# A change to a kernel

A Trainium2 kernel in Tile. Each change is traced through the code before it is run; then its result is given, and at the end why.

## The inputs

From the reference program:

~~~python
D_MODEL = 1024
BATCH = 1
SEQ = 256
DEPTH = 2
HEAD_DIM = 64
N_HEADS_MIX = 4
W_MIX = N_HEADS_MIX * HEAD_DIM
N_MIXERS = 4
QBLK = 128
ROPE_THETA = 500000.0
ROPE_DIMS = HEAD_DIM // 4
EPS = 1e-6
NEG = -1e30
BIG = 1e30
NSA_CMP_LEN = 32
NSA_CMP_STRIDE = 16
NSA_CMP_HIDDEN = 2 * HEAD_DIM
NSA_SEL_LEN = 64
NSA_TOPN = 16
NSA_WINDOW = 512
DIL_CONFIGS = ((128, 1), (512, 4), (2048, 16))
FOX_BIAS_INIT = 2.0
D_FF = 2816
N_EXPERTS = 8
TOP_K = 2
N_DENSE_LAYERS = (DEPTH + 1) // 2
N_MOE_LAYERS = DEPTH // 2
IN_SIZES = (W_MIX, 6 * HEAD_DIM, 3 * N_HEADS_MIX, 3 * W_MIX, 3 * W_MIX, 3 * W_MIX, N_HEADS_MIX, N_MIXERS * D_MODEL)
IN_COLS = sum(IN_SIZES)
POS_OFFSET_MAX = 4096
kernel_name = 'hybrid_nsa_dilated_stickbreak_fox_moe'
~~~

The reference program's inputs, by name, type and shape:

~~~text
x: float32 [1, 256, 1024]
c: float32 [1, 1024]
positions: int32 [1, 256]
w_ada: float32 [2, 1024, 6144]
b_ada: float32 [2, 6144]
norm_mix: float32 [2, 1024]
norm_ffn: float32 [2, 1024]
w_in: float32 [2, 1024, 7056]
qk_gain: float32 [2, 8, 64]
nsa_pe_k: float32 [2, 32, 64]
nsa_pe_v: float32 [2, 32, 64]
nsa_ck_w1: float32 [2, 2048, 128]
nsa_ck_w2: float32 [2, 128, 64]
nsa_cv_w1: float32 [2, 2048, 128]
nsa_cv_w2: float32 [2, 128, 64]
fox_bias: float32 [2, 4]
w_branch: float32 [2, 4, 256, 1024]
w_out: float32 [2, 1024, 1024]
ffn_w1: float32 [1, 1024, 2816]
ffn_w3: float32 [1, 1024, 2816]
ffn_w2: float32 [1, 2816, 1024]
router_w: float32 [1, 1024, 8]
moe_w1: float32 [1, 8, 1024, 2816]
moe_w3: float32 [1, 8, 1024, 2816]
moe_w2: float32 [1, 8, 2816, 1024]
~~~

## The kernel

This version passes the check below. Parts that the changes do not touch are left out, as marked.

~~~python
import math
from collections import deque
from contextlib import ExitStack
import numpy as np
import concourse.bass as bass
import concourse.tile as tile
from concourse import mybir
from concourse._compat import with_exitstack
F32 = mybir.dt.float32
F32R = mybir.dt.float32r
I32 = mybir.dt.int32
U32 = mybir.dt.uint32
AF = mybir.ActivationFunctionType
OP = mybir.AluOpType
AX = mybir.AxisListType
PSUM = bass.MemoryType.PSUM
P = 128
D = 1024
S = 256
L = 2
KD = D // P
NH = 4
DH = 64
# ... lines 24 to 27 left out
NEG = -1e30
# ... lines 29 to 64 left out
NQK = 1472
# ... lines 66 to 76 left out
def _consts():
# ... lines 78 to 95 left out
    cm = np.full((P, 2, 32), NEG)
# ... lines 97 to 107 left out
class Stream:
# ... lines 109 to 121 left out
        self.at = {p: i for i, p in enumerate(self.pieces)}
# ... lines 123 to 175 left out
    def _release(self, key):
        _, _, slot, free = self.loaded.pop(key)
# ... lines 178 to 222 left out
class Clock:
# ... lines 224 to 227 left out
        self.tiles = {}
# ... lines 229 to 233 left out
    def box(ap):
        q = ap.ap
        p0 = ap.start_partition()
        row = q[0][0] or 1
# ... lines 238 to 244 left out
    def tile(self, ap):
        n = ap.name
        if n not in self.tiles:
            acc = {}
            t = ap.tensor
            tag = getattr(t, "tag", None)
            if tag is not None:
                h = self.bufs.setdefault(tag, [])
                k = t.tag_meta.bufs
                if len(h) >= k:
                    acc[(0, P, 0, 1 << 30, None, True)] = max(self.tiles[h[-k]].values(), default=0.0)
                h.append(n)
            self.tiles[n] = acc
        return self.tiles[n]
# ... lines 259 to 279 left out
        for (b, recs, wr), bank in zip(accs, banks):
# ... lines 281 to 317 left out
                self.clk.note(self.name, op, o, i, "tile_position" in kw)
            return r
        return call
class Weave:
# ... lines 322 to 326 left out
        self.bank = None
    def add(self, gen, first=False):
# ... lines 329 to 332 left out
    def _step(self, th, force=False):
        gen, ready, wait = th
        t = self.clk.t
        if wait is not None and wait != "sync":
# ... lines 337 to 396 left out
def trunk(ctx, tc, A):
    nc = tc.nc
    clk = Clock(nc)
    pe, dv, sc, gp, sy = clk.pe, clk.dv, clk.sc, clk.gp, clk.sy
# ... lines 401 to 406 left out
    psx = ctx.enter_context(tc.tile_pool(name="psx", bufs=3, space=PSUM))
    psm = ctx.enter_context(tc.tile_pool(name="psm", bufs=2, space=PSUM))
    pst = ctx.enter_context(tc.tile_pool(name="pst", bufs=2, space=PSUM))
    psa = ctx.enter_context(tc.tile_pool(name="psa", bufs=1, space=PSUM))
    def bank(pool, name, tag):
        return pool.tile([P, 512], F32, name=name, tag=tag)
    px = lambda name: bank(psx, name, "x")
# ... lines 414 to 416 left out
    wv.bank = (pt("t0").tensor.tag, 2)
    pa = lambda name: bank(psa, name, "a")
# ... lines 419 to 425 left out
    def ada_ap(key):
        _, l, s, j = key
# ... lines 428 to 479 left out
    kp = kc.enter_context(tc.tile_pool(name="mixc", bufs=1))
    cstm = kp.tile([P, NCST2 - NCST0], F32, name="cstm")
    posi = kp.tile([P, 2], I32, name="posi")
    pe_t = kp.tile([P, L, 2, 16], F32, name="pe_t")
    cw2 = kp.tile([P, L, 2, DH], F32, name="cw2")
    foxb = kp.tile([P, L, NH], F32, name="foxb")
    cos = kp.tile([P, 2, 8], F32, name="cos")
    sin = kp.tile([P, 2, 8], F32, name="sin")
# ... lines 488 to 493 left out
    st.lane("aux")[1].append((wpool, "aux"))
# ... lines 495 to 504 left out
    def C(n, a=0, b=None):
        o, w = CST[n]
        t = cst
        if o >= NCST0:
            t, o = cstm, o - NCST0
        return t[:, o + a:o + (w if b is None else b)]
    ident = C("ident")
    idr = cpool.tile([P, P], F32R, name="idr")
    def rsqrt(y, t, a):
        dv.tensor_scalar(t.bitcast(I32), a.bitcast(I32), 1, None, op0=OP.logical_shift_right)
        dv.tensor_scalar(y.bitcast(I32), t.bitcast(I32), -1.0, float(0x5F3759DF), op0=OP.mult, op1=OP.add)
        for _ in range(3):
# ... lines 517 to 524 left out
    sc.activation(cact, cT, AF.Tanh, scale=0.5)
    dv.scalar_tensor_tensor(cact, cact, 1.0, cT, op0=OP.add, op1=OP.mult)
    dv.tensor_scalar(cact, cact, 0.5, None, op0=OP.mult)
    mod = {}
    def ada_mm(out, w, kk, start, stop):
        for g in range(4):
            pe.matmul(out[32 * g:32 * (g + 1), :], cact[:, kk:kk + 1].to_broadcast([P, 32]),
                      w[:, g * 256:(g + 1) * 256], start=start, stop=stop, tile_position=(0, 32 * g))
# ... lines 533 to 544 left out
    def warm(n):
        if n:
            ps = pm(f"warm{len(warms)}")
            warms.append(ps)
            for _ in range(n):
                pe.matmul(ps[:, 0:P], ident, ident, start=True, stop=True)
    warms = []
    def ada_cols(q, fill=lambda: warm(WARM[0])):
        ps = pa(f"ada0{q}")
        for s in (1, 0):
            w = st.raw(("adac", s, q)).rearrange("p (k n) -> p k n", k=KD)
            for k in range(2):
                for g in range(4):
                    pe.matmul(ps[32 * g:32 * (g + 1), s * S:(s + 1) * S],
                              cact[:, 2 * g + k:2 * g + k + 1].to_broadcast([P, 32]), w[:, 2 * g + k, :],
                              start=k == 0, stop=k == 1, tile_position=(0, 32 * g))
            st.raw_done(("adac", s, q))
        row = sm.tile([P, D], F32, name=f"adarow{q}", tag="adarow", bufs=1)[:, q % 2 * 512:(q % 2 + 1) * 512]
        dv.tensor_copy(row, ps)
        fill()
        ps = pt(f"adas{q}")
        for b in range(4):
            pe.matmul(ps[:, b:b + 1], row[:, b * P:(b + 1) * P], C("sel", 0, 1), start=True, stop=True)
        dv.tensor_tensor(mod0[:, :, 2 * q:2 * q + 2], ps[:, 0:4].rearrange("p (s b) -> p s b", s=2),
                         bada[:, 0, 0:2 * KD].rearrange("p (s d) -> p s d", s=2)[:, :, 2 * q:2 * q + 2], op=OP.add)
    def ada_thread(ls, step):
# ... lines 571 to 576 left out
        for l, s in ls:
# ... lines 578 to 595 left out
            for g in range(4):
                pe.matmul(ps[32 * g:32 * (g + 1), 0:256], C("ones", 0, 32), acc[:, g * 256:(g + 1) * 256], start=True,
                          stop=True, tile_position=(0, 32 * g))
# ... lines 599 to 602 left out
    class Gap:
# ... lines 604 to 609 left out
        def fill(self, n=1):
            for _ in range(n):
                if self.j == 0:
                    self.ps = px(f"adag{self.l}{self.s}")
# ... lines 614 to 628 left out
    def rope_tables():
# ... lines 630 to 632 left out
        dv.tensor_tensor(ang, pf[:, :, None].to_broadcast([P, 2, 8]),
                         C("inv")[:, None, :].to_broadcast([P, 2, 8]), op=OP.mult)
# ... lines 635 to 639 left out
        for bits in (6, 15, 24, None):
            cpart = np.float32(rest if bits is None else math.floor(rest * 2 ** bits) / 2 ** bits)
# ... lines 642 to 654 left out
    class Norm:
# ... lines 656 to 658 left out
        def feed(self, dp):
            sq = sm.tile([P, 512], F32, name=f"sq{self.tag}{dp}", tag="sq", bufs=3)
            sc.activation(sq, xT[:, 2 * dp:2 * dp + 2, :].rearrange("p a t -> p (a t)"), AF.Square)
            if dp == 1:
                gp.tensor_tensor(self.sq[0], self.sq[0], sq, op=OP.add)
            else:
                self.sq.append(sq)
            if dp == 3:
                self.ps = pm(f"nps{self.tag}")
                for n, sq in enumerate(self.sq):
                    for a in range(2):
                        for i in range(2):
                            pe.matmul(self.ps[:, i:i + 1], sq[:, a * S + i * P:a * S + (i + 1) * P], C("ones", 0, 1),
                                      start=(n + a + i == 0), stop=(n + a + i == 4))
        def feed_all(self):
# ... lines 674 to 683 left out
            for i in range(2):
                pe.matmul(self.ps[:, i:i + 1], sq[0][:, i * P:(i + 1) * P], C("ones", 0, 1), start=True, stop=True)
        def stats(self, fill=lambda: None):
# ... lines 687 to 693 left out
            for _ in range(3):
                for i in range(2):
                    c = slice(i, i + 1)
                    dv.scalar_tensor_tensor(t[:, c], y[:, c], m[:, c], y[:, c], op0=OP.mult, op1=OP.mult)
                for i in range(2):
                    c = slice(i, i + 1)
# ... lines 700 to 702 left out
            for i in range(2):
                pe.matmul(self.rb[:, i * P:(i + 1) * P], y[:, i:i + 1].to_broadcast([P, P]), ident, start=True,
                          stop=True)
        def tiles(self, ds, l, which, each=None):
            s = 0 if which == 0 else 3
            g1 = sm.tile([P, KD], F32, name="g1", tag="g1")
            c = slice(ds[0], ds[-1] + 1)
# ... lines 710 to 713 left out
            def first(d):
# ... lines 715 to 718 left out
                if d in on_pool:
                    sc.activation(u, u, AF.Identity, bias=sh[:, d:d + 1])
                    sc.activation(hh[:, d, :], u, AF.Copy)
# ... lines 722 to 724 left out
            for d in ds:
                if d + 1 in ds:
                    first(d + 1)
                if d in on_pool:
                    gp.tensor_tensor(hl[:, d, :], us[d], hh[:, d, :].bitcast(F32), op=OP.subtract)
# ... lines 730 to 732 left out
                if each is not None:
# ... lines 734 to 743 left out
    def tok_part(ps, w, h, ks, n=256):
# ... lines 745 to 750 left out
    def feat_chunk(key, ps):
        for h, w in enumerate(st.halves(key)):
# ... lines 753 to 755 left out
    def tok_chunk(key, ps, n):
        for h, w in enumerate(st.halves(key)):
# ... lines 758 to 760 left out
    def acc_chunk(key, ps4, xh, xl, first, then=None, mid=None):
# ... lines 762 to 764 left out
        if then is None:
            for h, (wh, wl) in enumerate(st.halves(key)):
                for d in range(KD):
                    part(h, d, wh, wl, False)
                if h == 0 and mid is not None:
# ... lines 770 to 775 left out
                    for d in (2 * dp, 2 * dp + 1):
                        part(h, d, *w01[h], h == 1 and d % 2 == 1)
                then(dp)
    def mixer(l, mb, mp, pre):
        qk = mp.tile([P, 2, NQK], F32, name="qk")
        vt = mp.tile([P, 2, NV], F32, name="vt")
# ... lines 782 to 791 stand in the diff
        g3 = gate.rearrange("p i (h g) -> p i h g", g=3)
        G, oT, TP, cm = {}, {}, {}, {}
        done = {}
        has = lambda *ks: (lambda: max(done[k] for k in ks) if all(k in done for k in ks) else False)
        def mark(k):
            done[k] = max(clk.t["dv"], clk.t["sc"]) + clk.HOP
        rx, rP, rT, rO = Ring(3, "cbdsw"), Ring(2, "cbdsw"), Ring(2, "cbdsw"), Ring(2, "cbda")
        rq0, rq1 = Ring(1, "cd"), Ring(1, "ba")
        def evac_tok(ps, c0, n):
            v = ps.rearrange("p (i n) -> p i n", i=2)
            a, b = c0, c0 + n
            if a < NQK:
                e = min(b, NQK)
                sc.activation(qk[:, :, a:e], v[:, :, 0:e - a], AF.Copy)
                sq = mp.tile([P, 2, 256], F32, name="qsq", tag="t2k", bufs=2)
                sc.activation(sq[:, :, 0:e - a], qk[:, :, a:e], AF.Square)
                dv.reduce_sum(ss[:, :, a // DH:e // DH],
                              sq[:, :, 0:e - a].rearrange("p i (h d) -> p i h d", d=DH), axis=AX.X)
            if b > NQK:
                s0 = max(a, NQK)
                sc.activation(vt[:, :, s0 - NQK:b - NQK], v[:, :, s0 - a:b - a], AF.Copy)
        def norm_heads(h0, h1, rows):
            n = h1 - h0
            a = mp.tile([P, 2, 8], F32, name="ha", tag="ha", bufs=2)
            y = mp.tile([P, 2, 8], F32, name="hy", tag="hy", bufs=2)
            t = mp.tile([P, 2, 8], F32, name="ht", tag="ht", bufs=2)
            av, yv, tv = a[:, :, 0:n], y[:, :, 0:n], t[:, :, 0:n]
            dv.tensor_scalar(av, ss[:, :, h0:h1], 1.0 / DH, EPS, op0=OP.mult, op1=OP.add)
            rsqrt(yv, tv, av)
            yield
            q = qk[:, :, h0 * DH:h1 * DH].rearrange("p i (h d) -> p i h d", d=DH)
            dv.tensor_tensor(q, q, yv[:, :, :, None].to_broadcast([P, 2, n, DH]), op=OP.mult)
            yield
            for (r0, r1, gi) in rows:
                q = qk[:, :, r0 * DH:r1 * DH].rearrange("p i (h d) -> p i h d", d=DH)
                dv.tensor_tensor(q, q, gain[:, gi:gi + 1, :][:, None].to_broadcast([P, 2, r1 - r0, DH]), op=OP.mult)
                yield
        def rope(h0, h1):
            n = h1 - h0
            v = qk[:, :, h0 * DH:h1 * DH].rearrange("p i (h d) -> p i h d", d=DH)
            x1, x2 = v[:, :, :, 0:8], v[:, :, :, 8:16]
            ts = mp.tile([P, 512], F32, name="rp", tag="t2k", bufs=2).rearrange("p (j i h d) -> p j i h d", j=4, i=2, h=8)
            t = [ts[:, j, :, 0:n, :] for j in range(4)]
            cb = cos[:, :, None, :].to_broadcast([P, 2, n, 8])
            sb = sin[:, :, None, :].to_broadcast([P, 2, n, 8])
# ... lines 837 to 844 left out
        def transp(name, srcs, tag):
            n = len(srcs)
            ps = pt("ps" + name)
            for j, f in enumerate(srcs):
                for i in range(2):
                    pe.transpose(ps[:, j * S + i * P:j * S + (i + 1) * P], f(i), ident)
            t = mp.tile([P, n, S], F32, name=name, tag=tag)
# ... lines 852 to 868 stand in the diff
        def part(src, c0, n):
            return lambda i: src[:, i, c0:c0 + n]
        def pair(c0):
            return part(qk, c0, P)
        def flip_twice(out, src):
            for j in range(2):
                pe.matmul(out[j * DH:(j + 1) * DH, :], src, ident, start=True, stop=True, tile_position=(0, j * DH))
        def scores(name, q, k, kshared=None):
            tk = [None]
# ... lines 878 to 891 stand in the diff
            if out is None:
                kp = [None]
                yield lambda: rP.take(1, kp, name)
                Pm = mp.tile([P, 1552], F32, name="P" + name, tag="Pm", bufs=2)
                p0 = Pm[:, 0:512].rearrange("p (h k) -> p h k", h=NH)
                p1 = Pm[:, 512:1536].rearrange("p (h k) -> p h k", h=NH)
            else:
                out, kp = out
                p0, p1 = out[:, :, 0:P], out[:, :, P:384]
            mx = mp.tile([P, 8], F32, name="mx", tag="mx", bufs=2)
            su = mp.tile([P, 8], F32, name="su", tag="su", bufs=2)
            def exps(i, p, hs):
                for h in hs:
                    j = i * 4 + h
                    sc.activation(p[:, h, :], p[:, h, :], AF.Exp, bias=mx[:, j:j + 1], accum_out=su[:, j:j + 1])
            dv.scalar_tensor_tensor(p0, s0.rearrange("p (h k) -> p h k", h=NH), 0.125, m0, op0=OP.mult, op1=OP.add)
            dv.tensor_reduce(mx[:, 0:4], p0, axis=AX.X, op=OP.max, negate=True)
            yield
# ... lines 910 to 923 stand in the diff
                s2 = su.rearrange("p (i h) -> p i h", i=2)
                dv.tensor_tensor(s2, s2, gate, op=OP.mult)
            dv.tensor_tensor(p0, p0, su[:, 0:4][:, :, None].to_broadcast([P, NH, P]), op=OP.mult)
            yield
            for a in range(2):
                pp = p1[:, 2 * a:2 * a + 2, :]
                dv.tensor_tensor(pp, pp, su[:, 4 + 2 * a:6 + 2 * a][:, :, None].to_broadcast([P, 2, S]), op=OP.mult)
                yield
            cm["P" + name] = (p0, p1, kp)
        def stick(name):
            s0, s1, tk = cm.pop("S" + name)
            ku, kp = [None], [None]
            both = [None]
            yield lambda: rP.take(2, both, name)
            ku[0], kp[0] = both[0][:1], both[0][1:]
            U = mp.tile([P, 1552], F32, name="U" + name, tag="Pm", bufs=2)
            Pm = mp.tile([P, 1552], F32, name="P" + name, tag="Pm", bufs=2)
            t0 = Pm[:, 0:512].rearrange("p (h k) -> p h k", h=NH)
            t1 = Pm[:, 512:1536].rearrange("p (h k) -> p h k", h=NH)
            u0 = U[:, 0:516].rearrange("p (h k) -> p h k", h=NH)
            u1 = U[:, 516:1544].rearrange("p (h k) -> p h k", h=NH)
            gp.memset(u0[:, :, P:P + 1], 1.0)
            gp.memset(u1[:, :, S:S + 1], 1.0)
# ... lines 947 to 953 stand in the diff
            zb = C("zero", 0, 1)
            for t, u, w in ((t0, u0, P), (t1, u1, S)):
                dv.tensor_scalar(u[:, :, 0:w], t, -0.5, 0.5, op0=OP.mult, op1=OP.add)
                dv.tensor_tensor(u[:, :, w - P:w], u[:, :, w - P:w], Mb, op=OP.max)
                yield
                for h in range(NH):
                    dv.tensor_tensor_scan(u[:, h, 0:w][:, ::-1], u[:, h, 0:w][:, ::-1], zb.to_broadcast([P, w]), 1.0,
# ... lines 961 to 963 left out
                for a in range(2):
                    hs = slice(2 * a, 2 * a + 2)
# ... lines 966 to 968 left out
            cm["P" + name] = (t0, t1, kp)
        def pT(name):
            p0, p1, kp = cm.pop("P" + name)
            kt = [None]
            yield lambda: rT.take(1, kt, name)
            yield "sync"
            t = mp.tile([P, 1536], F32, name="T" + name, tag="PT", bufs=2)
            for a in range(2):
                ps = pt(f"t{name}{a}")
                for b in range(2):
                    h = 2 * a + b
                    pe.transpose(ps[:, b * S:b * S + P], p0[:, h, :], ident)
                    pe.transpose(ps[:, b * S + P:b * S + S], p1[:, h, 0:P], ident)
                sc.activation(t[:, a * 512:(a + 1) * 512], ps, AF.Copy)
                yield
            ps = pt(f"t{name}2")
            for h in range(NH):
                pe.transpose(ps[:, h * P:(h + 1) * P], p1[:, h, P:S], ident)
            sc.activation(t[:, 1024:1536], ps, AF.Copy)
            rP.give(kp)
            yield
            cm["T" + name] = (t[:, 0:1024].rearrange("p (h q) -> p h q", h=NH),
                              t[:, 1024:1536].rearrange("p (h q) -> p h q", h=NH), kt)
        def pv(mi, name, parts, extra=None):
            ko_ = [None]
# ... lines 994 to 1015 stand in the diff
            ol = mb.tile([P, 512], F32R, name="ol" + name, tag="ol", bufs=2)
            sc.activation(oh, ps, AF.Copy)
            dv.tensor_tensor(ol, ps, oh.bitcast(F32), op=OP.subtract)
            oT[mi] = (oh, ol, ko_)
            yield
        def compress_in():
            yield "sync"
            ps = pt("cin")
            for n, f in enumerate((part(qk, C_KC, DH), part(vt, V_VC, DH))):
                for i in range(2):
                    flip_twice(ps[:, (2 * n + i) * P:(2 * n + i + 1) * P], f(i))
            for kv in range(2):
                blk = mp.tile([P, 512], F32, name=f"blk{kv}", tag=f"blk{kv}").rearrange("p (j c) -> p j c", j=16)
                gp.memset(blk, 0.0)
                v = ps[:, kv * S:(kv + 1) * S].rearrange("p (c j r) -> p c j r", c=16, j=8)
                for par in range(2):
                    r = slice(par * DH, (par + 1) * DH)
                    for jh in range(2):
                        dv.tensor_tensor(blk[r, jh * 8:jh * 8 + 8, 0:15],
                                         v[r, jh:jh + 15, :, par].rearrange("p c j -> p j c"),
                                         pe_t[r, l, kv, jh * 8:jh * 8 + 8][:, :, None].to_broadcast([DH, 8, 15]),
                                         op=OP.add)
                cm[("blk", kv)] = blk
            yield
        def compress_hidden(kv):
            w = st.raw(("cw", l, kv)).rearrange("p (j n) -> p j n", j=16)
            blk = cm[("blk", kv)]
            ps = pt(f"ch{kv}")
            for r in range(4):
                for g in range(4):
                    j = 4 * r + g
                    pe.matmul(ps[32 * g:32 * (g + 1), 0:P], blk[:, j, :], w[:, j, :], start=(r == 0), stop=(r == 3),
                              tile_position=(0, 32 * g))
            st.raw_done(("cw", l, kv))
            t = mp.tile([P, P], F32, name=f"chs{kv}", tag="chs", bufs=2)
            dv.tensor_copy(t, ps[:, 0:P])
            cm[("hid", kv)] = t
        def compress_out():
            ps = pt("ch2")
            for kv in range(2):
                pe.matmul(ps[:, kv * 32:(kv + 1) * 32], cm[("hid", kv)], C("sel"), start=True, stop=True)
            x = mp.tile([P, 64], F32, name="gx", tag="gx", bufs=1)
            y = mp.tile([P, 64], F32, name="gy", tag="gy", bufs=1)
# ... lines 1059 to 1063 left out
            sc.activation(y, y, AF.Tanh, scale=math.sqrt(2 / math.pi))
            yield
            dv.scalar_tensor_tensor(y, y, 1.0, x, op0=OP.add, op1=OP.mult)
            gb = mp.tile([P, 6, 32], F32, name="gb")
            dv.tensor_scalar(gb[:, 0, :], y[:, 0:32], 0.5, None, op0=OP.mult)
            dv.tensor_scalar(gb[:, 2:6, :], y[:, 32:64][:, None, :].to_broadcast([P, 4, 32]), 0.5, None, op0=OP.mult)
            w2d = mp.tile([P, 2, DH], F32, name="w2d")
            gp.tensor_copy(w2d, cw2[:, l, 0][:, None, :].to_broadcast([P, 2, DH]))
# ... lines 1072 to 1076 left out
            kc = mp.tile([P, 2, 32], F32, name="ckc")
            vc = mp.tile([P, NH, DH], F32, name="cvc")
            gp.memset(kc, 0.0)
            gp.memset(vc, 0.0)
            for j in range(2):
                sc.activation(kc[j * DH:(j + 1) * DH, j, :], ps[j * DH:(j + 1) * DH, 0:32], AF.Copy)
            for h in range(NH):
                sc.activation(vc[32 * h:32 * (h + 1), h, :], ps[32 * h:32 * (h + 1), 64:128], AF.Copy)
            cm["kc"], cm["vc"] = kc, vc
            yield
        def cmp_attn():
            kc, q = cm["kc"], TP["anr"]
# ... lines 1089 to 1091 left out
            ps = px("cs")
# ... lines 1093 to 1096 left out
            pc = mp.tile([P, 512], F32, name="pc", tag="blk0")[:, 0:256].rearrange("p (i h k) -> p i h k", i=2, h=NH)
            for i in range(2):
                dv.scalar_tensor_tensor(pc[:, i], ps[:, i * P:(i + 1) * P].rearrange("p (h k) -> p h k", h=NH), 0.125,
                                        C("cmask", i * 32, i * 32 + 32)[:, None, :].to_broadcast([P, NH, 32]),
                                        op0=OP.mult, op1=OP.add)
            rx.give(tk)
            mx = mp.tile([P, 8], F32, name="cmx", tag="cmx", bufs=2)
            su = mp.tile([P, 8], F32, name="csu", tag="csu", bufs=2)
            f = pc.rearrange("p i h k -> p (i h) k")
            dv.tensor_reduce(mx, f, axis=AX.X, op=OP.max)
            dv.tensor_tensor(f, f, mx[:, :, None].to_broadcast([P, 8, 32]), op=OP.subtract)
# ... lines 1108 to 1110 left out
            dv.reduce_sum(su, f, axis=AX.X)
            dv.reciprocal(su, su)
            s2 = su.rearrange("p (i h) -> p i h", i=2)
            dv.tensor_tensor(s2, s2, g3[:, :, :, 0], op=OP.mult)
            dv.tensor_tensor(s2, s2, C("valid")[:, :, None].to_broadcast([P, 2, NH]), op=OP.mult)
            dv.tensor_tensor(f, f, su[:, :, None].to_broadcast([P, 8, 32]), op=OP.mult)
            yield
            yield "sync"
            ps = pt("ct")
            for i in range(2):
                pe.transpose(ps[:, i * P:(i + 1) * P], pc[:, i].rearrange("p h k -> p (h k)"), ident)
            t = mp.tile([P, 512], F32, name="pcT", tag="blk1")[:, 0:S]
            sc.activation(t, ps[:, 0:S], AF.Copy)
# ... lines 1124 to 1131 stand in the diff
            lf = mp.tile([P, 2, NH], F32, name="lf")
            dv.tensor_tensor(x, vt[:, :, V_DF:V_DF + NH], foxb[:, l][:, None, :].to_broadcast([P, 2, NH]), op=OP.add)
            dv.scalar_tensor_tensor(y, x, -1.0, x, op0=OP.mult, op1=OP.max)
            yield
            sc.activation(y, y, AF.Exp, scale=-1.0)
# ... lines 1137 to 1141 left out
            kp = [None]
            yield lambda: rP.take(1, kp, "d")
            yield "sync"
            FBt = mp.tile([P, 1552], F32, name="FB", tag="Pm", bufs=2)
            FB = FBt[:, 0:1536].rearrange("p (h k) -> p h k", h=NH)
            for a in range(2):
                ps = pt(f"fb{a}")
                for b in range(2):
                    h = 2 * a + b
                    o = b * S
                    pe.matmul(ps[:, o:o + P], lf[:, 0, h:h + 1].to_broadcast([P, P]), C("U"), start=True, stop=True)
                    pe.matmul(ps[:, o + P:o + S], lf[:, 0, h:h + 1].to_broadcast([P, P]), C("ones"), start=True,
                              stop=False)
                    pe.matmul(ps[:, o + P:o + S], lf[:, 1, h:h + 1].to_broadcast([P, P]), C("U"), start=False, stop=True)
                v = ps.rearrange("p (b k) -> p b k", b=2)
                Cb = C("C")[:, None, :].to_broadcast([P, 2, P])
                f = FB[:, 2 * a:2 * a + 2, :]
                dv.tensor_tensor(f[:, :, 0:P], v[:, :, 0:P], Cb, op=OP.add)
                sc.activation(f[:, :, P:S], v[:, :, 0:P], AF.Copy)
                dv.tensor_tensor(f[:, :, S:384], v[:, :, P:S], Cb, op=OP.add)
                yield
            cm["FB"] = (FB, kp)
        def caus0():
            return C("C")[:, None, :].to_broadcast([P, NH, P])
        def caus1(a):
            return C("zero", 0, S)[:, None, :].to_broadcast([P, 2, S])
        def vv(c0, shared=False):
            return lambda kt, h: vt[:, kt, c0 + (0 if shared else h * DH):c0 + (0 if shared else h * DH) + DH]
        def unit_c():
            yield has("ck")
            yield "sync"
            yield from scores("c", cqT, ckT)
            rq0.give(cm["rq0c"])
            yield from stick("c")
            yield from pT("c")
            yield has("in10")
            yield from pv(0, "c", [(cm["Tc"], vv(V_C))])
        def unit_b():
            yield has("in3")
            yield from norm_heads(0, 8, [(0, 4, 4), (4, 8, 5)])
            yield from rope(0, 8)
            tk = [None]
            yield lambda: rq1.take(1, tk, "b")
            yield "sync"
            yield transp("bq", [pair(C_BQ), pair(C_BQ + P)], "qT1")
            yield transp_k("bk", [pair(C_BK), pair(C_BK + P)], "kT1", flip_once)
            yield "sync"
            yield from scores("b", TP["bq"], TP["bk"])
            rq1.give(tk)
            yield from softmax("b", C("ln0")[:, None, :].to_broadcast([P, NH, P]),
                               lambda a: C("ln1")[:, None, :].to_broadcast([P, 2, S]))
            yield from pT("b")
            yield has("in9")
            yield from pv(1, "b", [(cm["Tb"], vv(V_B))])
        def unit_d():
            yield has("in7")
            yield from norm_heads(15, 23, [(15, 19, 6), (19, 23, 7)])
            tk = [None]
            yield lambda: rq0.take(1, tk, "d")
            yield "sync"
            yield transp("dq", [pair(C_DQ), pair(C_DQ + P)], "qT0")
            yield transp_k("dk", [pair(C_DK), pair(C_DK + P)], "kT0", flip_once)
            yield has("in11")
            yield from fox()
            yield "sync"
# ... lines 1207 to 1213 stand in the diff
            yield has("in5")
            yield from norm_heads(8, 15, [(8, 12, 0), (12, 13, 2), (13, 14, 3), (14, 15, 1)])
            mark("kc")
            yield "sync"
            yield transp("anr", [pair(C_AQ), pair(C_AQ + P)], "anr")
            yield from rope(8, 14)
            mark("ra")
        def unit_a():
# ... lines 1222 to 1226 left out
            yield transp_k("kk", [part(qk, C_KS, DH), part(qk, C_KW, DH)], "kT1", flip_twice)
            yield has("in11")
            sc.activation(gate, vt[:, :, V_AG:V_AG + 12], AF.Tanh, scale=0.5)
            dv.tensor_scalar(gate, gate, 0.5, 0.5, op0=OP.mult, op1=OP.add)
            yield
            mark("gate")
            yield "sync"
            yield from scores("s", TP["ar"], TP["kk"], 0)
            yield from softmax("s", caus0(), caus1, g3[:, :, :, 1])
            yield "sync"
            yield from scores("w", TP["ar"], TP["kk"], 1)
            rq1.give(tk)
            yield from pT("s")
            yield from softmax("w", caus0(), caus1, g3[:, :, :, 2])
            yield from pT("w")
            yield has("pcT")
            yield from pv(3, "a", [(cm["Ts"], vv(V_VS, True)), (cm["Tw"], vv(V_VW, True))], cmp_extra)
        def unit_cmp():
            yield has("in7", "kc")
            yield from compress_in()
            for kv in range(2):
                key = ("cw", l, kv)
# ... lines 1249 to 1253 left out
            yield from compress_out()
            yield has("anr", "gate")
            yield "sync"
            yield from cmp_attn()
        tk0 = [None]
        rq0.take(1, tk0, "c")
        cm["rq0c"] = tk0
# ... lines 1261 to 1268 left out
            feat_chunk(("in", l, 0), ps)
        sc.activation(cqT, ps, AF.Copy)
        wv.main()
        if "pck" in pre:
            ps = pre["pck"]
# ... lines 1274 to 1280 stand in the diff
            c0 = j * 256
            n = min(256, NTOK - c0)
            if f"pt{j}" in pre:
                ps = pre[f"pt{j}"]
            else:
# ... lines 1286 to 1290 left out
        for it in mixf[l]:
            if it[0] == "mg":
                ps = pm(f"mg{it[2]}")
                feat_chunk(it, ps)
                g = mp.tile([P, 512], F32, name=f"G{it[2]}", tag="G", bufs=6)
                sc.activation(g, ps, AF.Tanh, scale=0.5)
                G[it[2]] = g
                wv.main()
            else:
                mi = it[2]
                wv.until(lambda: mi in oT)
                oh, ol, kt = oT.pop(mi)
                w01 = st.both(it)
                for b in range(4):
# ... lines 1305 to 1315 left out
                    else:
                        t2 = mp.tile([P, 512], F32, name="brt", tag="t2k", bufs=2)
                        dv.scalar_tensor_tensor(t2, g, 1.0, ps, op0=OP.add, op1=OP.mult)
                        gp.tensor_tensor(mv, mv, t2, op=OP.add)
                    if b == 3:
                        rO.give(kt)
# ... lines 1322 to 1336 left out
    def halve(l, merged, j):
# ... lines 1338 to 1340 left out
        sc.activation(mh, mv, AF.Copy, scale=0.5)
        dv.scalar_tensor_tensor(ml, mv, 0.5, mh.bitcast(F32), op0=OP.mult, op1=OP.subtract)
# ... lines 1343 to 1352 left out
    def ffn(fp, norm_next, gap):
# ... lines 1354 to 1356 left out
        def up(j):
# ... lines 1358 to 1368 left out
            sc.activation(ah, a, AF.Copy)
# ... lines 1370 to 1384 left out
    def moe(fp, nf, gap, consts):
# ... lines 1386 to 1391 left out
        sc.activation(rwh, rw, AF.Copy)
        dv.tensor_tensor(rwl, rw, rwh.bitcast(F32), op=OP.subtract)
        xe = mb.tile([P, 2, KD, SLOTS], F32R, name="xe", tag="merged")
        half = lambda e: 0 if e % 2 == 0 else 1 + e // 2 % 2
        def X(e):
            if half(e) == 2:
                return xe[:, 0], xe[:, 1]
            c = slice(half(e) * SLOTS, (half(e) + 1) * SLOTS)
# ... lines 1400 to 1408 left out
        def flipped(b):
            for (i, n), ps in flips.items():
                sc.activation((th, tl)[n][:, i, b * 512:(b + 1) * 512], ps, AF.Copy)
        def each(d):
            if d == 0:
                for i, n, bank_ in ((0, 0, px), (0, 1, px), (1, 0, pa), (1, 1, pt)):
# ... lines 1415 to 1423 left out
        for i in range(2):
            pe.transpose(lg[:, i * 8:(i + 1) * 8], lgT[:, i * P:(i + 1) * P], C("ident", 0, NE)[0:NE, :])
# ... lines 1426 to 1443 left out
        io = iota[:, S:S + NE][:, None, :].to_broadcast([P, 2, NE])
        for c, mk in enumerate((m1, m2)):
            dv.tensor_tensor(mk, io, f8[:, :, c:c + 1].to_broadcast([P, 2, NE]), op=OP.is_equal)
        dv.tensor_tensor(msk, m1, m2, op=OP.add)
        ps = pm("pos")
        pe.matmul(ps[:, 0:8], us, msk[:, 0], start=True, stop=True)
        pe.matmul(ps[:, 8:16], C("ones"), msk[:, 0], start=True, stop=False)
# ... lines 1451 to 1457 left out
        def gates():
            for i in range(2):
                pe.matmul(ps[:, 16:24], C("ones"), msk[:, i], start=i == 0, stop=i == 1)
            dv.tensor_reduce(cnt[:, 0:1], ps[:, 16:24], axis=AX.X, op=OP.max)
# ... lines 1462 to 1470 left out
        def onehot(e, off):
            dv.tensor_tensor(ohv, iota[:, off:off + SLOTS][:, None, None, :].to_broadcast([P, 2, 2, SLOTS]),
                             pos[:, :, e:e + 2][:, :, :, None].to_broadcast([P, 2, 2, SLOTS]), op=OP.is_equal)
        def flip_oh(e, tag, res):
            def f():
# ... lines 1476 to 1483 left out
                sc.activation(ohT, ps[:, 0:S], AF.Copy)
# ... lines 1485 to 1487 left out
        def gather(e):
            def pick(b, n):
                def f():
                    first = e == 0
                    ps = (px if first and n else pt)(f"g{e}{b}{n}")
# ... lines 1493 to 1498 left out
                    for k in range(2):
                        o = X(e + k)[n][:, 2 * b:2 * b + 2, :]
                        if first and n:
                            dv.tensor_copy(o, v[:, :, k])
                        else:
                            sc.activation(o, v[:, :, k], AF.Copy)
                return f
            return [pick(b, n) for b in range(4) for n in range(2)]
        def scale_y(banks, gs, tag):
            out = []
            for n in range(2):
                yh = mb.tile([P, 512], F32R, name=f"yh{tag}{n}", tag="oh", bufs=2)
                yl = mb.tile([P, 512], F32R, name=f"yl{tag}{n}", tag="ol", bufs=2)
                sc.activation(yh, banks[n], AF.Copy, scale=gs[:, 0:1])
                dv.scalar_tensor_tensor(yl, banks[n], gs[:, 0:1], yh.bitcast(F32), op0=OP.mult, op1=OP.subtract)
                out.append((yh, yl))
            return out
        def scatter_steps(yy, ohT, tag, final=None):
            def part(b):
                def f():
# ... lines 1519 to 1524 left out
                    if final is None:
                        t2 = sm.tile([P, 512], F32, name=f"sa{tag}{b}", tag="sq", bufs=3)
                        for t in range(2):
                            sc.activation(t2[:, t * S:(t + 1) * S], ps[:, t * S:(t + 1) * S], AF.Copy,
                                          scale=mod[(1, 5)][:, 2 * b + t:2 * b + t + 1])
# ... lines 1530 to 1544 left out
        more = deque()
        ybanks, acts, atT = {}, {}, {}
        def up_half(e, j, wi, ps):
            Xh, Xl = X(e)
            for h, (wh, wl) in enumerate(st.halves(("e1" if wi == 0 else "e3", e, j))):
# ... lines 1550 to 1555 left out
        def flip_act(e, j):
            a = acts.pop((e, j))
            p2 = pt(f"at{e}_{j}")
            for t in range(2):
                pe.transpose(p2[:, t * P:(t + 1) * P], a[:, t * P:(t + 1) * P], ident)
            at = sm.tile([P, 512], F32R, name=f"ath{e}_{j}", tag="sq", bufs=3)
            ath, atl = at[:, 0:256], at[:, 256:512]
            sc.activation(ath, p2[:, 0:256], AF.Copy)
            dv.tensor_tensor(atl, p2[:, 0:256], ath.bitcast(F32), op=OP.subtract)
            atT[(e, j)] = (ath, atl)
        def down(e, j):
            if j == 0:
                ybanks[e] = [px(f"y{e}_{n}") for n in range(2)]
            ath, atl = atT.pop((e, j))
            for h, (wh, wl) in enumerate(st.halves(("e2", e, j))):
# ... lines 1571 to 1574 left out
        for i, (e, j) in enumerate(pairs):
            if j == 0 and e % 2 and e + 1 < NE:
                more.append(lambda e=e: onehot(e + 1, 0))
                more.extend(gather(e + 1))
            ps = pm(f"u{e}_{j}")
            up_half(e, j, 0, ps)
            s = sm.tile([P, 512], F32, name=f"es{e}_{j}", tag="sq", bufs=3)[:, 0:256]
# ... lines 1582 to 1660 left out
        ps = {n: px(n) for n in ("pcq", "pck", "pt0")}
# ... lines 1662 to 1703 left out
    for l in range(L):
        nf = Norm(f"f{l}")
        with ExitStack() as mc:
            mp = mc.enter_context(tc.tile_pool(name=f"mix{l}", bufs=1, reuse_waits="tile"))
# ... lines 1708 to 1745 left out
def host_arrays(inputs):
    f = {k: np.asarray(v) for k, v in inputs.items()}
    def cols(w, n):
# ... lines 1749 to 1764 left out
    t0 = 512 + 9 * 256
# ... lines 1766 to 1797 left out
~~~

## The check

Each version is built for the chip and then run in the instruction-level simulator with its race detector on. The run must end, and the outputs must be finite and agree with the reference within bounds. A version can fail by a data race, a semaphore race, a deadlock, NaN or inf, wrong values, a read of memory that it has not written, or a refusal by the build. The simulator fills memory that was never written with NaN and refuses most reads of bytes that still belong to an earlier tile. Tile gives a tile its slot at its first write; tiles of one tag take their slots in the order in which the code first writes them, while other ready work may be reordered; a deadlock over slots is found when the kernel is built.

## Change 1, to the kernel above

~~~diff
--- before.py
+++ after.py
@@ -782,10 +782,7 @@
         gain = mp.tile([P, 8, DH], F32, name="gain")
         sy.dma_start(gain, A["qk_gain"][l].partition_broadcast(P))
         cqT = mp.tile([P, 2, S], F32, name="cqT", tag="qT0")
-        kT = {n: mp.tile([P, 2, 2, S], F32, name=n) for n in ("kT0", "kT1")}
-        for t in kT.values():
-            gp.memset(t, 0.0)
-        ckT = kT["kT0"]
+        ckT = mp.tile([P, 2, S], F32, name="ckT", tag="kT0")
         ss = mp.tile([P, 2, 23], F32, name="ss")
         merged = mb.tile([P, KD, S], F32, name="merged")
         gate = mp.tile([P, 2, 12], F32, name="gate")
@@ -852,17 +849,13 @@
             sc.activation(t, ps[:, :n * S], AF.Copy)
             TP[name] = t
             mark(name)
-        def key_blocks(t, ps):
-            for j in range(2):
-                r = slice(j * DH, (j + 1) * DH)
-                sc.activation(t[r, :, j, :], ps[r, :].rearrange("p (a k) -> p a k", a=2), AF.Copy)
         def transp_k(name, srcs, tag, flip):
             ps = pt("ps" + name)
             for j, f in enumerate(srcs):
                 for i in range(2):
                     flip(ps[:, j * S + i * P:j * S + (i + 1) * P], f(i))
-            t = kT[tag]
-            key_blocks(t, ps)
+            t = mp.tile([P, 2, S], F32, name=name, tag=tag)
+            sc.activation(t, ps.rearrange("p (a k) -> p a k", a=2), AF.Copy)
             TP[name] = t
         def flip_once(out, src):
             pe.transpose(out, src, ident)
@@ -878,14 +871,22 @@
             yield lambda: rx.take(3, tk, name)
             s0 = px(name + "s0")
             s1 = [px(name + "s1a"), px(name + "s1b")]
-            for p in range(2):
-                kt = k[:, p if kshared is None else kshared]
-                pe.matmul(s0[:, p * S:(p + 1) * S], q[:, p, 0:P], kt[:, :, 0:P], start=True, stop=True)
-            yield
-            for p in range(2):
-                kt = k[:, p if kshared is None else kshared]
-                pe.matmul(s1[p], q[:, p, P:S], kt, start=True, stop=True)
-                yield
+            def prod(out, h, q0, n):
+                p, j = divmod(h, 2)
+                r = slice(j * DH, (j + 1) * DH)
+                pe.matmul(out, q[r, p, q0:q0 + P], k[r, p if kshared is None else kshared, 0:n], start=True, stop=True,
+                          tile_position=(j * DH, 0))
+            for h in (0, 1, 2):
+                if h == 1:
+                    prod(s1[1][:, 0:S], 1, P, S)
+                else:
+                    prod(s0[:, h * P:(h + 1) * P], h, 0, P)
+            prod(s1[0][:, 0:S], 0, P, S)
+            prod(s1[1][:, S:512], 3, P, S)
+            prod(s1[0][:, S:512], 2, P, S)
+            for h in (1, 3):
+                prod(s0[:, h * P:(h + 1) * P], h, 0, P)
+            yield
             cm["S" + name] = (s0, s1, tk)
         def softmax(name, m0, m1, gate=None, out=None):
             s0, s1, tk = cm.pop("S" + name)
@@ -910,14 +911,14 @@
             exps(0, p0, range(4))
             yield
             for a in range(2):
-                pp = p1[:, 2 * a:2 * a + 2, :]
+                pp = p1[:, a::2, :]
                 dv.scalar_tensor_tensor(pp, s1[a].rearrange("p (h k) -> p h k", h=2), 0.125, m1(a), op0=OP.mult,
                                         op1=OP.add)
                 if a == 1:
                     rx.give(tk)
-                dv.tensor_reduce(mx[:, 4 + 2 * a:6 + 2 * a], pp, axis=AX.X, op=OP.max, negate=True)
+                dv.tensor_reduce(mx[:, 4 + a:8:2], pp, axis=AX.X, op=OP.max, negate=True)
                 yield
-                exps(1, p1, (2 * a, 2 * a + 1))
+                exps(1, p1, (a, a + 2))
                 yield
             dv.reciprocal(su, su)
             if gate is not None:
@@ -947,7 +948,7 @@
             sc.activation(t0, s0.rearrange("p (h k) -> p h k", h=NH), AF.Tanh, scale=0.0625)
             yield
             for a in range(2):
-                sc.activation(t1[:, 2 * a:2 * a + 2, :], s1[a].rearrange("p (h k) -> p h k", h=2), AF.Tanh, scale=0.0625)
+                sc.activation(t1[:, a::2, :], s1[a].rearrange("p (h k) -> p h k", h=2), AF.Tanh, scale=0.0625)
                 yield
             rx.give(tk)
             Mb = C("M")[:, None, :].to_broadcast([P, NH, P])
@@ -994,22 +995,30 @@
             yield lambda: rO.take(1, ko_, name)
             yield "sync"
             ps = pt("o" + name)
-            n_mm = 0
-            for p in range(2):
-                for i in range(2):
+            def run(ops):
+                for n in range(len(ops[0])):
+                    for j in range(2):
+                        cols, q0, lh, rh = ops[j][n]
+                        out = ps[j * DH:(j + 1) * DH, :].rearrange("p (a q) -> p a q", a=2)[:, cols, q0:]
+                        pe.matmul(out, lh, rh, start=(n == 0), stop=(n == len(ops[0]) - 1), tile_position=(0, j * DH))
+            if extra is not None:
+                ops = ([], [])
+                for j in range(2):
+                    for (t0, t1, _), v in parts:
+                        ops[j].append((slice(0, 2), 0, v(0, 0), t0[:, j::2, :]))
+                        ops[j].append((slice(0, 2), P, v(1, 0), t1[:, j::2, :]))
+                    for p in range(2):
+                        ops[j].append((slice(p, p + 1), 0, *extra(2 * p + j)))
+                run(ops)
+            else:
+                for p in range(2):
+                    ops = ([], [])
                     for j in range(2):
                         h = 2 * p + j
-                        out = ps[j * DH:(j + 1) * DH, p * S + i * P:p * S + (i + 1) * P]
-                        ops = []
                         for (t0, t1, _), v in parts:
-                            ops.append((v(0, h), t0[:, h, i * P:(i + 1) * P]))
-                            if i:
-                                ops.append((v(1, h), t1[:, h, :]))
-                        if extra is not None:
-                            ops.append(extra(h, i))
-                        for n, (lh, rh) in enumerate(ops):
-                            pe.matmul(out, lh, rh, start=(n == 0), stop=(n == len(ops) - 1), tile_position=(0, j * DH))
-                        n_mm += len(ops)
+                            ops[j].append((slice(p, p + 1), 0, v(0, h), t0[:, h:h + 1, :]))
+                            ops[j].append((slice(p, p + 1), P, v(1, h), t1[:, h:h + 1, :]))
+                    run(ops)
             for (_, _, kt), _ in parts:
                 rT.give(kt)
             oh = mb.tile([P, 512], F32R, name="oh" + name, tag="oh", bufs=2)
@@ -1124,8 +1133,8 @@
             cm["pcT"] = t
             mark("pcT")
             yield
-        def cmp_extra(h, i):
-            return (cm["vc"][:, h, :], cm["pcT"][:, i * P:(i + 1) * P])
+        def cmp_extra(h):
+            return (cm["vc"][:, h, :], cm["pcT"][:, None, :])
         def fox():
             x = mp.tile([P, 2, NH], F32, name="fx", tag="fx", bufs=1)
             y = mp.tile([P, 2, NH], F32, name="fy", tag="fy", bufs=1)
@@ -1207,7 +1216,7 @@
             yield from scores("d", TP["dq"], TP["dk"])
             rq0.give(tk)
             FB, kp = cm["FB"]
-            yield from softmax("d", FB[:, :, 0:P], lambda a: FB[:, 2 * a:2 * a + 2, P:384], out=(FB, kp))
+            yield from softmax("d", FB[:, :, 0:P], lambda a: FB[:, a::2, P:384], out=(FB, kp))
             yield from pT("d")
             yield from pv(2, "d", [(cm["Td"], vv(V_D))])
         def prep_a():
@@ -1274,7 +1283,7 @@
         else:
             ps = pm("pck")
             feat_chunk(("in", l, 1), ps)
-        key_blocks(ckT, ps)
+        sc.activation(ckT, ps.rearrange("p (a k) -> p a k", a=2), AF.Copy)
         mark("ck")
         wv.main()
         for j in range(10):
~~~

### Trace

1. The hunks, in order.
- a. `kT0`, `kT1` [P,2,2,S] and their GpSimd memsets go. `ckT` becomes [P,2,S], tag "kT0".
- b. `key_blocks` goes. `transp_k` allocates a [P,2,S] tile under its tag and fills it with one ScalarE copy.
- c. `scores`: eight K=64 matmuls with `tile_position=(j * DH, 0)` into banks `s0`, `s1[0]`, `s1[1]` (pool psx, tag "x"), one yield.
- d. `softmax`: `p1[:, a::2, :]`, `mx[:, 4 + a:8:2]`, `exps` over (a, a+2).
- e. `stick`: `t1[:, a::2, :]`.
- f. `pv`: new order, wider outputs and new start flags in one `pt` bank.
- g. `cmp_extra(h)` returns all 256 columns of `pcT`.
- h. The fox mask becomes `FB[:, a::2, P:384]`.
- i. `ckT` is filled by one copy.

2. Hunks a, b, i. Is any byte of k read unwritten now that the memsets are gone? The copy `sc.activation(t, ps.rearrange("p (a k) -> p a k", a=2), AF.Copy)` writes 128 partitions × 512 columns. The flips fill ps at j*256 + i*128 = 0, 128, 256, 384. `flip_twice` writes partitions 0-63 and 64-127, so `kk` holds the shared key on both halves. For `bk`, `dk`, `ckT`, partition half j of pair p is head 2p+j, the layout of q. Every byte is written, and the tiles shrink from 4 KiB to 2 KiB per partition.

3. Slots. Tag "kT0" serves `ckT`, then `dk`; `mp` has bufs=1. `dk` is written after `rq0.take(1, tk, "d")`, and `rq0.give(cm["rq0c"])` follows `scores("c", ...)`, so all reads of `ckT` are traced earlier. Tag "kT1" serves `bk` and `kk`. unit_b takes and gives rq1 around `bk`. unit_a gives rq1 after `scores("w", ...)`; its take lies in lines left out. The printed lines form no slot cycle.

4. Hunk c, run by hand. `prod(out, h, q0, n)` has p, j = divmod(h, 2).
- M1: h=0, row tile 0, s0[0:128], queries 0:128, keys 0:128.
- M2: h=1, row tile 64, s1[1][0:256], queries 128:256.
- M3: h=2, row tile 0, s0[256:384].
- M4: h=0, row tile 0, s1[0][0:256].
- M5: h=3, row tile 64, s1[1][256:512].
- M6: h=2, row tile 0, s1[0][256:512].
- M7: h=1, row tile 64, s0[128:256].
- M8: h=3, row tile 64, s0[384:512].

The operands `q[r, ...]` and `k[r, ...]` start at partition j*64, equal to the tile row. Each output has 128 partitions from 0, equal to column 0. All three banks are fully covered. Every matmul has start=True, stop=True; a start clears bits and leaves data, so the packed columns keep their values.

5. Which banks receive writes from two row tiles? s1[0] takes M4 and M6, both row tile 0. s1[1] takes M2 and M5, both row tile 64. s0 takes M1 and M3 from row tile 0, then M7 and M8 from row tile 64, on all four quadrants. The Trainium skill, page "PSUM — Partial Sum Buffer", states that different row tiles may not access one bank at the same time, that software must synchronise them, and that two such writes into one bank × quadrant raise the collision error.

6. Does anything order M3 before M7? Tile gives two TensorE instructions queue order only. No semaphore wait that covers M3 and no yield stands between them, and the columns are disjoint, so there is no data dependency. The Trainium skill, page "TensorE: Matmul & The Clock Gate", states that matmuls start and end in program order, but that matmuls on different row tiles run concurrently, a few ns apart. Order of ends does not say M3 ended before M7 started.

7. Do M4, M5, M6 close the gap? M4 and M6 sit on row tile 0 behind M3, each streaming 256 columns through the same array rows. M7 starts no earlier than M6 and follows M5 on row tile 64. In time on the chip that puts at least M4's stream between M3 and M7, so an actual overlap is unlikely. It remains a distance in time: no line makes a row-tile-64 instruction depend on the completion of M3. The Trainium skill does not say that a later matmul on the same row tile acts as a completion fence for another tile. For a detector that counts ordering edges, the pair (M3, M7) on bank s0 is unordered, in the first call `scores("c", cqT, ckT)`.

8. Hunks d, e, h. s1[a] holds heads a and a+2 (M4, M6: 0, 2; M2, M5: 1, 3). `p1[:, a::2, :]` selects those heads. `mx[:, 4 + a:8:2]` gives columns 4, 6 for a=0 and 5, 7 for a=1. `exps(1, p1, (a, a + 2))` reads j = 4 + h, the same columns. The later scaling by `su[:, 4 + 2 * a:6 + 2 * a]` indexes by head after all exps. `ln1` and `caus1` are broadcast over heads. For "d", `pp` and `m1(a)` are the same view `FB[:, a::2, 128:384]`, in place element for element. s0 still has head h at h*128. The indices agree.

9. Hunk f, `extra is None`. For p=0 the order is n=0: j=0, j=1 with start, then n=1: j=0, j=1 without. j=0 writes partitions 0-63, j=1 partitions 64-127: different quadrants, independent zero regions. n=0 writes columns 0:256 from `t0[:, h:h + 1, :]` (256 queries). n=1 adds onto 128:256 from `t1` (128 queries), where the bits are set. For p=1 the start clears bits over the bank after p=0 has finished, and columns 256:512 are built the same way. All rows are tile row 0 with K=128. The sums are right.

10. Hunk f with `extra`, and g. Each ops[j] has 2×2 + 2 = 6 entries. n=0 writes all 512 columns of the half with start, rhs `t0[:, j::2, :]` = heads j, j+2, matching cols p=0, 1 for h = 2p+j; N = 512 fits one bank. n=1 adds onto columns 128:256 and 384:512. n=2, 3 repeat for `Tw`. `v(0, 0)` is valid because `vv(..., True)` ignores h. n=4, 5 add `vc[:, h, :]` against `pcT[:, None, :]`, shape [128,1,256], onto p's 256 columns. `pcT` is written over 0:S before `mark("pcT")`, and `has("pcT")` precedes `pv`. One start per quadrant pair, issued first, keeps the accumulation whole.

11. Weighing. Steps 2, 3, 8, 9 and 10 close on printed lines. The one open item is bank s0, written from row tiles 0 and 64 with queue order alone between M3 and M7. The three intervening matmuls, two of them on row tile 0, may satisfy the detector's model, in which case the version passes. No wait orders the pair, so the forecast is a PSUM bank conflict in the first `scores` call, reported as a data race.

Verdict before the run: it fails with a data race (chance of passing: 42 in 100).

### Result

The version failed with a data race.

~~~text
PsumBankConflict: PSUM bank conflict (core 0): PE WRITE(cs0_664) and the earlier PE WRITE(cs0_664) both use PSUM bank 0, partitions 0-31, and nothing orders them: the earlier instruction is PE instruction #325 and engine PE is only synchronized with PE instructions through #274. PSUM collision: two Tensor Engine matmuls from different row tiles (stationary operands at SBUF partitions 0 and 64, tiling mode 64x128) write the same PSUM bank quadrant (partitions 0-127 and 0-127) without ordering. The PE array runs different row tiles of one tiling mode concurrently; on trn2 this is NRT error 1004 (PSUM_COLLISION) at 4 or more fp32 columns per matmul and silently wrong sums at 1-2 columns.
Prior Instruction I-669 :  PE Matmult out=[dt.float32@cs0_664_set+256:[[512, 128], [1, 128]]] in=[dt.float32@ckT_584_set+256:[[512, 64], [1, 128]], dt.float32@cqT_583_set+256:[[512, 64], [1, 128]]] start_tensor_calc=True stop_tensor_calc=True tile_size=(64, 128) tile_position=(0, 0) 
Current Instruction I-673 :  PE Matmult out=[dt.float32@cs0_664_set+128:[[512, 128], [1, 128]]] in=[dt.float32@ckT_584_set+32768:[[512, 64], [1, 128]], dt.float32@cqT_583_set+32768:[[512, 64], [1, 128]]] start_tensor_calc=True stop_tensor_calc=True tile_size=(64, 128) tile_position=(64, 0) 
~~~

## Trying a fix

Steps 5 to 7 found it: I-669, at cs0 offset 256 on tile row 0, is M3; I-673, at offset 128 on row 64, is M7. PE is synchronized only through #274, before #325. The repair tried here is to complete M1 and M3 before M7 and M8.

~~~diff
--- before.py
+++ after.py
@@ -882,4 +882,6 @@
                 else:
                     prod(s0[:, h * P:(h + 1) * P], h, 0, P)
+            sp = s0.rearrange("p (h k) -> p h k", h=NH)
+            dv.tensor_copy(sp[:, 1::2, 0:1], sp[:, 0::2, 0:1])
             prod(s1[0][:, 0:S], 0, P, S)
             prod(s1[1][:, S:512], 3, P, S)
~~~

The VectorE copy reads columns 0 and 256, so it waits for M1 and M3. It writes columns 128 and 384, which M7 and M8 overwrite, so each waits for it even if reordered. No bank or slot is added, and start=True replaces the copied values. The remaining risks are a different thread order from the extra clocked instruction and a later fault hidden so far; both weigh less than the four explicit dependencies. Chance of passing: 82 in 100.

The patched version passed the check.

The pass confirms that the VectorE copy orders M7 and M8 behind M1 and M3, and that no later fault stops this kernel; the patched version was not run on a chip. The patch cures the fault: its byte dependencies become real waits. M7 and M8 now wait for VectorE as well. The row-tiled products, smaller key tiles and three banks stay. Among the printed lines no second bank is written from two row tiles.

## Why change 1 failed

The rule comes from the Trainium skill, page "PSUM — Partial Sum Buffer": different row tiles may not write one bank × quadrant at once, and software must synchronise them. Disjoint columns do not help. Before the change, full-height operands `q[:, p, 0:P]` against zero-padded keys protected these lines, with no row tiling.

On a chip an overlap gives error 1004; whether these two writes overlap with three matmuls between them is not run.

The trace in hindsight. Steps 5 and 6 decided it, and they hold. The first result settles the doubt of steps 7 and 11: intervening matmuls, two of them on row tile 0, do not count as ordering for the detector. It leaves the chip timing of step 7 open. Step 3 rested in part on a left-out line, unit_a's take of `rq1`. The failing run stopped in `scores`, before it could test `pv`. The patched version keeps the change's lines in `softmax`, `stick` and `pv` as they were, so its pass supports steps 2, 3, 8, 9 and 10 together, though no run tested any of those hunks alone.

To carry over. When a change splits a matmul into row tiles, as `tile_position=(j * DH, 0)` does here, list for each PSUM bank × quadrant the row tiles that write it. A bank × quadrant written from two row tiles of one tiling mode needs a real wait or an explicit drain between them, for instance a wait through an instruction of another engine that reads the first tile's output and writes bytes the second overwrites, or a separate PSUM tile per row tile. For the detector, other matmuls placed between the writes do not by themselves order them.
